# A change to a kernel

A Trainium2 kernel in raw Bass. Each change is traced through the code before it is run; then its result is given, and at the end why.

## The inputs

From the reference program:

~~~python
D_MODEL = 1024
BATCH = 1
SEQ = 256
DEPTH = 2
N_MIXERS = 2
N_GLA_LAYERS = (DEPTH + 1) // 2
N_ATTN_LAYERS = DEPTH // 2
GRID_W = 64
GLA_HEADS = 4
GLA_KEY_DIM = D_MODEL // 2
GLA_VAL_DIM = D_MODEL
GLA_DK = GLA_KEY_DIM // GLA_HEADS
GLA_DV = GLA_VAL_DIM // GLA_HEADS
GLA_GATE_RANK = 16
GLA_GATE_NORMALIZER = 16.0
GLA_CHUNK = 64
GLA_IN_DIM = 2 * GLA_KEY_DIM + 2 * GLA_VAL_DIM + 2 * GLA_GATE_RANK
ATTN_HEAD_DIM = 128
ATTN_Q_HEADS = D_MODEL // ATTN_HEAD_DIM
ATTN_KV_HEADS = 2
ATTN_GROUP = ATTN_Q_HEADS // ATTN_KV_HEADS
ATTN_QKV_DIM = (ATTN_Q_HEADS + 2 * ATTN_KV_HEADS) * ATTN_HEAD_DIM
QUERY_BLOCK = 128
ROPE_THETA = 10000.0
ROPE_PAIRS_PER_AXIS = ATTN_HEAD_DIM // 4
D_FF = 2816
CONV_WIDTH = 3
NORM_EPS = 1e-6
DEPTH_2 = 1
D_CONV = 1024
CONV_WIDTH_2 = 31
RWKV_HEAD = 64
RWKV_HEADS = D_MODEL // RWKV_HEAD
D_RWKV = RWKV_HEADS * RWKV_HEAD
DECAY_LORA = 64
AAA_LORA = 64
TS_WIDTH = 3 * D_RWKV + DECAY_LORA + AAA_LORA
RMS_EPS = 1e-6
LN_EPS = 1e-5
def setup_inputs(seed=0):
    out = dict(first_inputs(seed))
    for name, value in second_inputs(seed + 1).items():
        if name != "x":
            out[name + "_2"] = value
    return out
def setup_inputs(seed=0):
    import zlib
    import numpy as np
    out = dict(_drawn_inputs(seed))
    spreads = {}
    factors = {'norm_mix': 4.296,
     'norm_ffn': 5.729,
     'gla_b_gate_f': 2.891,
     'gla_b_gate_b': 2.954,
     'gla_norm': 8.0,
     'attn_q_norm': 23.378,
     'attn_k_norm': 28.658,
     'ffn_b_conv': 5.969,
     'ada_b_2': 8.0,
     'norm_g_2': 3.24,
     'conv_b_2': 64.0,
     'conv_ln_g_2': 64.0,
     'conv_ln_b_2': 64.0,
     'rwkv_w2_2': 64.0,
     'rwkv_a0_2': 8.0,
     'rwkv_a2_2': 3.282,
     'rwkv_k_k_2': 64.0,
     'rwkv_k_a_2': 8.0,
     'rwkv_gn_g_2': 52.12,
     'rwkv_gn_b_2': 64.0}
    for name, (base, spread) in spreads.items():
        noise = np.random.default_rng([zlib.crc32(name.encode()), seed]).standard_normal(out[name].shape)
        drawn = base * np.exp(spread * noise) if base else spread * noise
        out[name] = __import__('jax').numpy.asarray(drawn.astype(out[name].dtype))
    for name, factor in factors.items():
        out[name] = (out[name] * factor).astype(out[name].dtype)
    return out
~~~

## The kernel

This version passes the check below. Parts that the changes do not touch are left out, as marked.

~~~python
from contextlib import ExitStack
import numpy as np
import concourse.bass as bass
from concourse import mybir
F32 = mybir.dt.float32
F32R = mybir.dt.float32r
I32 = mybir.dt.int32
ALU = mybir.AluOpType
ACT = mybir.ActivationFunctionType
AX_X = mybir.AxisListType.X
P = 128
D = 1024
T = 256
KT = D // P
FF = 2816
FI = FF // 256
CH = 64
NC = T // CH
GH_ = 4
QH, KVH = 8, 2
RING = 3
# ... lines 22 to 27 left out
N_GIN = 0
N_GOUT = N_GIN + 12
# ... lines 30 to 56 left out
def bank_of(n):
    if N_GIN + 8 <= n < N_GOUT:
        return 1
    if N_AOUT <= n < N_F1:
        return 5 + (n - N_AOUT) % RING
    if N_ROUT <= n < N_ROUT + 2:
        return 4 + n - N_ROUT
    return n % RING if n < N_L3 else n % 2
# ... lines 65 to 104 left out
    src = s % CH
# ... lines 106 to 109 left out
        lo, hi = (a, b) if lev == 0 else (b, a)
        m = (a // (2 * h) == b // (2 * h)) & (lo // h % 2 == 0) & (hi // h % 2 == 1)
        dst = c.view(np.int32) if lev == 0 else c
# ... lines 113 to 119 left out
        self.eng, self.sem, self.n, self.turn = eng, sem, 0, None
    def done(self, ins):
        ins.then_inc(self.sem, 1)
        self.n += 1
# ... lines 124 to 128 left out
    def step(self, ins):
        self.done(ins)
        self.all()
    def enter(self, i, per):
        self.turn, self.first = (i, per), self.n
# ... lines 134 to 137 left out
def program(nc, a, out):
    with ExitStack() as ctx:
        def sb(name, shape, dt=F32):
            return ctx.enter_context(nc.sbuf_tensor(name, shape, dt))[:]
        sems = {}
        def sem(name):
            if name not in sems:
                sems[name] = ctx.enter_context(nc.semaphore(name))
            return sems[name]
        X = sb("x", [P, KT, T])
        HF = sb("hf", [P, KT, T])
        xh_at = nc.sbuf_base + -nc.sbuf_base % 32
        XH, XL = sb("xh", [P, KT, T], F32R), sb("xl", [P, KT, T], F32R)
        XB = nc.alloc_sbuf_tensor_at("x_returned", [P, KT, T], F32, offset=xh_at)[:]
        pair_at = nc.sbuf_base + -nc.sbuf_base % 32
        PAIR = sb("pair_tiles", [P, 16, T])
        GH = nc.alloc_sbuf_tensor_at("gh", [P, KT, T], F32R, offset=pair_at)[:]
        GL = nc.alloc_sbuf_tensor_at("gl", [P, KT, T], F32R, offset=pair_at + KT * T * 4)[:]
        RAW = sb("raw", [P, RING, KT, BW])
        WH = sb("wh", [P, RING, KT, BW], F32R)
        WL = sb("wl", [P, RING, KT, BW], F32R)
        big_at = nc.sbuf_base + -nc.sbuf_base % 32
# ... lines 160 to 166 stand in the diff
                                                    offset=big_at + (tile + KT * j) * T * 4)[:]
                            for j, part in enumerate(("hi", "lo"))]
            else:
                EARLY[i] = EARLY[1]
        V = sb("vecs", [P, NV])
        C = sb("consts", [P, NCST])
        U = sb("u", [P, 2, 2, T + 2])
        RS = sb("rs", [P, T])
        small = sb("small", [P, 64])
# ... lines 176 to 179 left out
        eps_rms, eps_ln, eps_gn, half_ln = (C[:, NCST - 4 + j:NCST - 3 + j] for j in range(4))
        PS = [ctx.enter_context(nc.psum_tensor(f"bank{i}", [P, 512], F32))[:] for i in range(4)]
# ... lines 182 to 184 left out
        def cst(name):
            return C[:, CC[name][0]:CC[name][1]]
        def vec(name, j=0, n=1):
            return V[:, COL[name] + j:COL[name] + j + n]
        ident, ones, blk, rot = cst("ident"), cst("ones"), cst("blk"), cst("rot")
        def big(j, n=KT):
            return BIG[:, j, 0:n, :]
        BT = BIG[:, :, :, :].rearrange("p j k t -> p (j k) t")
# ... lines 193 to 197 left out
        w_hi_ready, w_lo_ready, block_done = sem("w_hi_ready"), sem("w_lo_ready"), sem("block_done")
        evacuated = sem("evacuated")
        out_added = sem("out_added")
        consts_landed = sem("consts_landed")
        def split_hi(act, n, i=0):
            act.wait_ge(raw_landed[n % RING], 16 * (n // RING + 1) + 16 * i)
            if n >= RING:
                act.wait_ge(block_done, n - RING + 1 + RING * i)
            nc.scalar.activation(WH[:, n % RING, :, :], RAW[:, n % RING, :, :], ACT.Copy)\
                .then_inc(w_hi_ready, 1)
# ... lines 208 to 211 left out
        def load(sp, n, src, i=0):
            if n >= RING:
                sp.wait_ge(w_lo_ready, n - RING + 1 + RING * i)
            dst = RAW[:, n % RING, :, :]
            if len(src.shape) == 4:
                dst = dst.rearrange("p (k c) n -> p k c n", k=2)
            sp.dma_start(dst, src).then_inc(raw_landed[n % RING], 16)
# ... lines 219 to 226 left out
        def split_lo_half(dve, n, half):
# ... lines 228 to 230 left out
            ins = nc.vector.tensor_tensor(WL[:, n % RING, ks, :], RAW[:, n % RING, ks, :],
# ... lines 232 to 234 left out
        def cols(w, c0):
            return w[:, c0:c0 + BW].rearrange("(k p) n -> p k n", p=P)
        def three(ps, wh, wl, xh, xl, start, stop, moving_weights=False):
            if moving_weights:
                nc.tensor.matmul(ps, xh, wh, start=start, stop=False)
                nc.tensor.matmul(ps, xh, wl, start=False, stop=False)
                return nc.tensor.matmul(ps, xl, wh, start=False, stop=stop)
            nc.tensor.matmul(ps, wh, xh, start=start, stop=False)
            nc.tensor.matmul(ps, wh, xl, start=False, stop=False)
            return nc.tensor.matmul(ps, wl, xh, start=False, stop=stop)
        def product(pe, n, bank, xh, xl, i=0, moving_weights=False, ready=None, between_halves=None):
            pe.wait_ge(w_lo_ready, n + 1 + RING * i)
            s = n % RING
            for m in range(2):
                ps = PS[bank][:, m * T:(m + 1) * T]
                ms = slice(m * P, (m + 1) * P)
                if m and between_halves:
                    between_halves()
                for k in range(KT):
                    if ready and m == 0:
                        ready(k)
                    if moving_weights:
                        last = three(ps, WH[:, s, k, :], WL[:, s, k, :], xh[:, k, ms], xl[:, k, ms],
                                     k == 0, k == KT - 1, True)
                    else:
                        last = three(ps, WH[:, s, k, ms], WL[:, s, k, ms], xh[:, k, :], xl[:, k, :],
                                     k == 0, k == KT - 1)
            last.then_inc(block_done, 1)
        E_GIN = 0
# ... lines 264 to 266 left out
        E_L3 = E_F1 + 2 * FI
# ... lines 268 to 288 stand in the diff
            columns(a["gla_w_in"], N_GIN + 1, BW, 11)
            columns(a["gla_w_out"], N_GOUT, 0, 4)
# ... lines 291 to 321 left out
                    sp.wait_ge(sem("normed"), 20)
# ... lines 323 to 331 left out
        Q, K = tiles(0, 4), tiles(4, 4)
        VT = BIG[:, 1, :, :].rearrange("p (a b) t -> p a (b t)", a=2)
        SG = tiles(16, 8)
        LA = tiles(24, 8)
        QD, KI, KE = tiles(32, 8), tiles(40, 8), tiles(48, 8)
        TMP8 = tiles(56, 8)
        OT = tiles(56, 8)
# ... lines 339 to 342 left out
        ATTS = [ATT, HF[:, 6, :].rearrange("p (a t) -> p a t", a=2)]
# ... lines 344 to 350 stand in the diff
            bank, at = [(5, 0), (7, 0), (5, 1), (7, 1), (6, 0), (2, 0)][q]
# ... lines 352 to 356 left out
        QK_AT = (8, 0, 2, 4, 6)
# ... lines 358 to 392 left out
        sc_col = small[:, 0:8]
# ... lines 394 to 401 stand in the diff
                pool.dma_start(ada_ring[k % 2], ada_v[:, k, :]).then_inc(sem(f"ada_landed{k % 2}"), 16)
        between = {}
# ... lines 404 to 407 left out
        def put_blocks(s, names, last=24):
# ... lines 409 to 435 left out
        def _(pe):
            def sums(i):
                for g in range(4):
                    pe.wait_ge(sem("squares_ready"), 4 * i + g + 1)
                    for k in (2 * g, 2 * g + 1):
                        last = nc.tensor.matmul(PS[3][:, 0:T], ones, HF[:, k, :], start=k == 0, stop=k == KT - 1)
                last.then_inc(sem("square_sums"), 1)
            def early_product(i, n, bank):
                eh, el = EARLY[i]
                pe.wait_ge(w_lo_ready, n + 1)
                s = n % RING
# ... lines 447 to 453 stand in the diff
                            pe.wait_ge(sem("squares_ready"), 4 * i + k // 2 + 1)
                            for kk in (k - 1, k):
                                summed = nc.tensor.matmul(PS[3][:, 0:T], ones, HF[:, kk, :], start=kk == 0,
                                                          stop=kk == KT - 1)
                            if k == KT - 1:
                                summed.then_inc(sem("square_sums"), 1)
                last.then_inc(block_done, 1)
            def out_projection(n0, a0, xh, xl, ready=None):
                for j in range(4):
                    if j >= RING:
                        pe.wait_ge(out_added, a0 + j - RING + 1)
                    product(pe, n0 + j, bank_of(n0 + j), xh, xl, ready=None if j else ready)
# ... lines 466 to 469 left out
                        pe.wait_ge(sem("rms_split"), 4 * (2 * layer + 1) + k // 2 + 1)
# ... lines 471 to 512 left out
            def ada(k):
                pe.wait_ge(sem(f"ada_landed{k % 2}"), 16 * (k // 2 + 1))
                if k == 0:
                    pe.wait_ge(sem("silu_c_ready"), 1)
                    pe.wait_ge(sem("rstd_ready"), 2)
                scaled = sc_col[:, k:k + 1].broadcast_to([P, 32])
                for j in range(6):
                    q = 32 * (j % 4)
# ... lines 521 to 549 stand in the diff
                for d in range(2):
                    for tt in range(2):
                        ts = slice(tt * P, (tt + 1) * P)
                        last = nc.tensor.matmul(PS[3][:, (2 * d + tt) * P:(2 * d + tt + 1) * P],
                                                KI[:, 4 * d + h, ts], QD[:, 4 * d + h, ts], start=True, stop=True)
                last.then_inc(sem("att_scores"), 1)
# ... lines 556 to 565 left out
                    pe.wait_ge(sem("states_ready"), h)
# ... lines 567 to 579 left out
                    pe.wait_ge(sem("gla_out_taken"), h)
                pe.wait_ge(sem("att_masked"), h + 1)
                pe.wait_ge(sem("states_ready"), h + 1)
# ... lines 583 to 597 left out
            def gla_gate(j, m):
                n = N_GIN + 8 + j
                if m == 0:
                    pe.wait_ge(w_lo_ready, n + 1)
                    pe.wait_ge(evacuated, E_GIN + 8 + j)
                for k in range(KT):
                    last = three(PS[1][:, m * T:(m + 1) * T], WH[:, n % RING, k, m * P:(m + 1) * P],
                                 WL[:, n % RING, k, m * P:(m + 1) * P], XH[:, k, :], XL[:, k, :],
# ... lines 606 to 634 stand in the diff
                if k % 2 == 0:
                    pe.wait_ge(sem("rms_split"), 8 + k // 2 + 1)
# ... lines 637 to 656 left out
                    pe.wait_ge(sem("rstd_ready"), 3)
# ... lines 658 to 774 left out
                        pe.wait_ge(sem("rms_split"), 16 + k // 2 + 1)
# ... lines 776 to 998 left out
            def out_last(n):
                pe.wait_ge(w_lo_ready, n + 1)
                bank_freed(n)
                for m in range(2):
                    for k in range(KT):
                        ps, wh, wl, xh, xl = operands(n, m, k)
                        last = three(OUT_LAST[m], wh, wl, xh, xl, k == 0, k == KT - 1)
# ... lines 1006 to 1012 stand in the diff
# ... lines 1013 to 1021 left out
        def _(act):
            ch = Chain(act, sem("act_steps"))
            def ck(ap):
                return ap.rearrange("p (c t) -> p c t", c=NC)
            def logs_and_exps():
                nc.scalar.preload_act_table_set("natural_log_exp_and_others")
            def rsqrt(dst, sums, scale, eps, name):
                ch.step(nc.scalar.activation(dst, sums, ACT.Ln, scale=scale, bias=eps))
                nc.scalar.activation(dst, dst, ACT.Exp, scale=-0.5).then_inc(sem(name), 1)
            def squares(i, src=X):
                for g in range(4):
                    if i:
                        act.wait_ge(sem("x_ready"), 4 * (i - 1) + g + 1)
                    nc.scalar.activation(HF[:, 2 * g:2 * g + 2, :], src[:, 2 * g:2 * g + 2, :], ACT.Square)\
                        .then_inc(sem("squares_ready"), 1)
            def early(i, w):
                for g in range(4):
                    act.wait_ge(sem("x_ready"), 4 * (i - 1) + g + 1)
                    for k in (2 * g, 2 * g + 1):
                        ins = nc.scalar.activation(EARLY[i][0][:, k, :], X[:, k, :], ACT.Identity, scale=vec(*w(k)))
                    ins.then_inc(sem("early_hi"), 1)
                    nc.scalar.activation(HF[:, 2 * g:2 * g + 2, :], X[:, 2 * g:2 * g + 2, :], ACT.Square)\
                        .then_inc(sem("squares_ready"), 1)
            def norm_split(i, last=False, then=None):
                logs_and_exps()
                act.wait_ge(sem("square_sums"), i + 1)
                rsqrt(RS, PS[3][:, 0:T], 1.0 / D, eps_rms, "rstd_ready")
                if last:
                    return
                if then is not None:
                    split_hi(act, then)
                for g in range(4):
                    act.wait_ge(sem("normed"), 4 * i + g + 1)
                    nc.scalar.activation(XH[:, 2 * g:2 * g + 2, :], HF[:, 2 * g:2 * g + 2, :], ACT.Copy)\
                        .then_inc(sem("rms_hi"), 1)
            def take(n, j, e0, dst, func=ACT.Copy, scale=1.0):
                if n + 2 < N_END:
                    split_hi(act, n + 2)
                act.wait_ge(block_done, n + 1)
                src = PS[bank_of(n)][:, :].rearrange("p (m t) -> p m t", m=2)
                nc.scalar.activation(dst, src, func, scale=scale).then_inc(evacuated, 1)
# ... lines 1063 to 1072 left out
            def mlp(layer, n0):
# ... lines 1074 to 1089 left out
                with act.Fori(0, FI - 1) as i:
# ... lines 1091 to 1097 left out
                    split_hi(act, n0 + 6, i)
                hidden_hi(g0, FI - 1)
# ... lines 1100 to 1140 stand in the diff
                    act.wait_ge(sem("gla_decayed"), 1)
# ... lines 1142 to 1173 stand in the diff
            mlp(0, N_F0)
            act.wait_ge(sem("ada_summed"), KT)
            nc.scalar.activation(ada_rows[0], PS[2][:, :], ACT.Copy).then_inc(sem("ada_rows_ready"), 1)
            nc.scalar.activation(ada_rows[1][0:64, :], PS[3][0:64, :], ACT.Copy).then_inc(sem("ada_rows_ready"), 1)
# ... lines 1178 to 1444 left out
            split_hi_whole(N_OUT + 2)
# ... lines 1446 to 1453 stand in the diff
                .then_inc(sem("x_weighted"), 1)
            act.wait_ge(sem("square_sums"), 6)
            rsqrt(RS, PS[3][:, 0:T], 1.0 / D, eps_rms, "rstd_ready")
        @block.vector
        def _(dve):
            ch = Chain(dve, sem("dve_steps"))
# ... lines 1460 to 1466 stand in the diff
                    dve.wait_ge(sem("rms_hi"), 4 * i + g + 1)
                    v.tensor_tensor(XL[:, gs, :], HF[:, gs, :], XH[:, gs, :].bitcast(F32), ALU.subtract)\
                        .then_inc(sem("rms_split"), 1)
                for g in range(4):
                    for k in (2 * g, 2 * g + 1):
                        ins = v.scalar_tensor_tensor(HF[:, k, :], src[:, k, :], vec(*w(k)), RS[:, :], ALU.mult, ALU.mult)
                    if modulate:
                        ch.step(ins)
                        for k in (2 * g, 2 * g + 1):
# ... lines 1476 to 1483 stand in the diff
                        between()
# ... lines 1485 to 1491 stand in the diff
                                                 ALU.mult, ALU.subtract)
                ins.then_inc(sem("early_split"), 1)
            def times_rstd(dst, bank):
                v.tensor_tensor(dst, PS[bank][:, :].rearrange("p (m t) -> p m t", m=2),
                                spread(RS.unsqueeze(1), [P, 2, T]), ALU.mult).then_inc(evacuated, 1)
            def lo(n):
                if n < N_END:
                    split_lo(dve, n)
# ... lines 1500 to 1508 left out
                    dve.sem_inc(sem("x_ready"), 1)
# ... lines 1510 to 1515 left out
            def mlp(layer, n0, e0, early=None):
# ... lines 1517 to 1563 left out
                for q in range(4):
# ... lines 1565 to 1569 left out
                    v.tensor_tensor(x, x, PS[4 + q][:, :].rearrange("p (m t) -> p m t", m=2), ALU.add)\
                        .then_inc(sem("x_ready"), 1)
                    if early and q:
# ... lines 1573 to 1615 stand in the diff
# ... lines 1616 to 1625 left out
            def states(h):
# ... lines 1627 to 1633 left out
                for j in range(1, 3):
# ... lines 1635 to 1637 left out
                    ins = v.scalar_tensor_tensor(sbk[:, j, :], sbk[:, j - 1, :], decay(1, 3 - j), kv_piece(3 + j),
# ... lines 1639 to 1641 left out
                ins.then_inc(sem("states_ready"), 1)
            masked(0)
            for h in range(GH_):
                if h >= 2:
                    dve.wait_ge(sem("gla_out_summed"), h - 1)
# ... lines 1647 to 1668 stand in the diff
            second_mix = lambda k: ("norm_mix", 8 + k)
            mlp(0, N_F0, E_F0, (2, second_mix))
            def first_keys():
                dve.wait_ge(block_done, N_QKV + 1)
# ... lines 1673 to 1676 left out
            def qk_norm(*groups):
                for e in groups:
                    gs = slice(QK_AT[e], QK_AT[e] + 2)
# ... lines 1680 to 1847 left out
                    ch.done(v.tensor_tensor_scan(CUM, cst("scan"), SIG, 0.0, ALU.mult, ALU.add))
# ... lines 1849 to 1966 left out
            for j in range(4):
# ... lines 1968 to 1970 left out
                for m in range(2):
# ... lines 1972 to 1974 left out
# ... lines 1975 to 1983 stand in the diff
            for g in range(4):
                gs = slice(2 * g, 2 * g + 2)
# ... lines 1986 to 2012 left out
~~~

## The check

Each version is built for the chip and then run in the instruction-level simulator with its race detector on. The run must end, and the outputs must be finite and agree with the reference within bounds. A version can fail by a data race, a semaphore race, a deadlock, NaN or inf, wrong values, a read of memory that it has not written, or a refusal by the build. The simulator fills memory that was never written with NaN and refuses most reads of bytes that still belong to an earlier tile. The race detector takes semaphore waits and drains, with what follows from them, as order. Queue order serves between TensorE's matmuls and transposes, except in the row-tile case below; on another engine it does not order a compute instruction's write after an earlier compute instruction's read, whatever the distance. It also counts as data races, when nothing orders them, two engines on one PSUM bank and 32-partition quadrant, reads included; two matmuls from different row tiles of one tiling mode into one bank and quadrant; and two Pool instructions in which different Q7 cores both read or both write the same 16 partitions, the cores being counted from each operand's start partition. A wait on an engine's compute instruction covers its earlier compute instructions. Most reads of SBUF or PSUM bytes last written under another tensor's name are refused, padding included.

## Change 1, to the kernel above

~~~diff
--- before.py
+++ after.py
@@ -160,7 +160,7 @@
         BIG = sb("big", [P, 8, KT, T])
         CYH, CYL, YH = (nc.alloc_sbuf_tensor_at(name, [P, KT, T], F32R, offset=big_at + tile * T * 4)[:]
                         for name, tile in (("conv_y_hi", 55), ("conv_y_lo", 32), ("rwkv_y_hi", 8)))
-        EARLY = {}
+        EARLY = {0: [GH, GL]}
         for i, tile in ((1, 0), (2, 44), (3, 0)):
             if i < 3:
                 EARLY[i] = [nc.alloc_sbuf_tensor_at(f"early_{part}{i}", [P, KT, T], F32R,
@@ -268,21 +268,18 @@
         def taken(n):
             return E_L3 + n - N_L3 + 1
         w_r = sb("w_r", [P, KT, 32])
-        w_up = BT[0:16, 48:52, :].rearrange("p (d a) t -> p d (a t)", d=2)
+        w_up = BT[0:32, 48:52, :].rearrange("p (d a) t -> p d (a t)", d=2)
         w_lora = BT[:, 24:28, :].rearrange("p a (b c) -> p (a b) c", c=128)
         w2a2 = BT[:, 28:32, :].rearrange("p a b -> p (a b)")
         w_in = a["w_in_2"]
         block = ctx.enter_context(nc.Block())
         @block.sync
         def _(sp):
-            sp.dma_start(X[:, :, :], a["x"]).then_inc(sem("x_landed"), 16)
+            sp.dma_start(V[:, :], a["vecs"]).then_inc(sem("vecs_landed"), 16)
+            for g in range(4):
+                sp.dma_start(X[:, 2 * g:2 * g + 2, :], a["x"][:, 2 * g:2 * g + 2, :]).then_inc(sem(f"x_landed{g}"), 16)
+            load(sp, N_GIN, cols(a["gla_w_in"], 0))
             sp.dma_start(C[:, :], a["consts"]).then_inc(consts_landed, 16)
-            sp.dma_start(V[:, :], a["vecs"]).then_inc(consts_landed, 16)
-            load(sp, N_GIN, cols(a["gla_w_in"], 0))
-            sp.dma_start(w_r[:, :, :], a["gla_w_in"][:, 3072:3104].rearrange("(k p) n -> p k n", p=P))\
-                .then_inc(sem("rank_landed"), 16)
-            sp.dma_start(w_up[:, 0, :], a["gla_w_gate_up_f"]).then_inc(sem("rank_landed"), 16)
-            sp.dma_start(w_up[:, 1, :], a["gla_w_gate_up_b"]).then_inc(sem("rank_landed"), 16)
             def columns(w, n0, c0, count):
                 for j in range(count):
                     load(sp, n0 + j, cols(w, c0 + j * BW))
@@ -344,7 +341,7 @@
         GSQ = [HF[:, 2 * h:2 * h + 2, :] for h in range(3)] + [tiles(44, 2)]
         GRS = tiles(40, 4)
         DEC = small[:, 8:40]
-        R16 = U[0:16, 0, :, 1:T + 1]
+        R32 = U[0:32, 0, 0, 1:T + 1]
         CV, CG = tiles(32, 2), tiles(34, 2)
         SGT, HID = tiles(36, 2), tiles(38, 2)
         def kv_piece(q):
@@ -394,8 +391,13 @@
         ada_v = a["ada_w_2"].rearrange("(k p) n -> p k n", p=P)
         @block.gpsimd
         def _(pool):
+            pool.dma_start(w_r[:, :, :], a["gla_w_in"][:, 3072:3104].rearrange("(k p) n -> p k n", p=P))\
+                .then_inc(sem("rank_landed"), 16)
+            pool.wait_ge(sem("u_zeroed"), 1)
+            pool.dma_start(w_up[0:16, 0, :], a["gla_w_gate_up_f"]).then_inc(sem("rank_landed"), 16)
+            pool.dma_start(w_up[16:32, 1, :], a["gla_w_gate_up_b"]).then_inc(sem("rank_landed"), 16)
             pool.wait_ge(sem("rms_split"), 4)
-            pool.wait_ge(sem("gla_out_split"), 2)
+            pool.wait_ge(sem("gla_out_split"), GH_)
             for k in range(KT):
                 if k >= 2:
                     pool.wait_ge(sem("ada_summed"), k - 1)
@@ -447,7 +449,7 @@
                 for m in range(2):
                     for k in range(KT):
                         if m == 0 and k % 2 == 0:
-                            pe.wait_ge(sem("early_split"), 4 * (i - 1) + k // 2 + 1)
+                            pe.wait_ge(sem("early_split"), 4 * i + k // 2 + 1)
                         last = three(PS[bank][:, m * T:(m + 1) * T], WH[:, s, k, m * P:(m + 1) * P],
                                      WL[:, s, k, m * P:(m + 1) * P], eh[:, k, :], el[:, k, :], k == 0, k == KT - 1)
                         if m == 0 and k % 2:
@@ -521,29 +523,38 @@
                     last = nc.tensor.matmul(PS[2 + j // 4][q:q + 32, :], scaled, ada_ring[k % 2][:, j * 512:(j + 1) * 512],
                                             start=k == 0, stop=k == KT - 1, skip_group_check=True)
                 last.then_inc(sem("ada_summed"), 1)
-            pe.wait_ge(consts_landed, 32)
-            sums(0)
+            def start_product(n):
+                eh, el = EARLY[0]
+                pe.wait_ge(w_lo_ready, n + 1)
+                for m in range(2):
+                    ms = slice(m * P, (m + 1) * P)
+                    for k in range(KT):
+                        last = three(PS[bank_of(n)][:, m * T:(m + 1) * T], WH[:, n % RING, k, ms],
+                                     WL[:, n % RING, k, ms], eh[:, k, :], el[:, k, :], k == 0, k == KT - 1)
+                last.then_inc(block_done, 1)
             def normed_tile(k):
                 if k % 2 == 0:
                     pe.wait_ge(sem("rms_split"), k // 2 + 1)
-            product(pe, N_GIN, 0, XH, XL, ready=normed_tile)
-            pe.wait_ge(sem("rank_landed"), 48)
-            for d in range(2):
-                for k in range(KT):
-                    last = nc.tensor.matmul(PS[3][0:16, d * T:(d + 1) * T], w_r[:, k, 16 * d:16 * d + 16],
-                                            HF[:, k, :], start=k == 0, stop=k == KT - 1)
+            pe.wait_ge(consts_landed, 16)
+            sums(0)
+            pe.wait_ge(sem("rank_weighted"), 1)
+            for k in range(KT):
+                last = nc.tensor.matmul(PS[3][0:32, T:2 * T], w_r[:, k, :], X[:, k, :], start=k == 0, stop=k == KT - 1)
             last.then_inc(sem("rank_rows"), 1)
-            product(pe, N_GIN + 1, 1, XH, XL)
+            pe.wait_ge(sem("early_split"), 4)
+            start_product(N_GIN)
             pe.wait_ge(sem("rank_rows_taken"), 1)
             for d in range(2):
                 for h in range(GH_):
                     last = nc.tensor.matmul(PS[4 + 2 * d + h // 2][:, (h % 2) * T:(h % 2 + 1) * T],
-                                            w_up[:, d, h * P:(h + 1) * P], R16[:, d, :], start=True, stop=True)
-            last.then_inc(sem("gate_logits"), 1)
+                                            w_up[:, d, h * P:(h + 1) * P], R32, start=True, stop=True)
+                last.then_inc(sem("gate_logits"), 1)
+            start_product(N_GIN + 1)
             for j in range(2, 8):
                 if j >= RING:
                     pe.wait_ge(evacuated, E_GIN + j - RING + 1)
-                product(pe, N_GIN + j, bank_of(N_GIN + j), XH, XL, moving_weights=j >= 4)
+                product(pe, N_GIN + j, bank_of(N_GIN + j), XH, XL, moving_weights=j >= 4,
+                        ready=normed_tile if j == 2 else None)
             def gla_scores(h):
                 if h:
                     pe.wait_ge(sem("att_masked"), h)
@@ -606,29 +617,55 @@
                                  k == 0, k == KT - 1)
                 if m:
                     last.then_inc(block_done, 1)
-            def gla_sums(pair):
-                pe.wait_ge(sem("gla_squares"), 2 * pair + 2)
-                for h in (2 * pair, 2 * pair + 1):
-                    for v in range(2):
-                        last = nc.tensor.matmul(PS[5 + pair][:, (h % 2) * T:(h % 2 + 1) * T], ones,
-                                                GSQ[h][:, v, :], start=v == 0, stop=v == 1)
+            def gla_sums(h):
+                pe.wait_ge(sem("gla_squares"), h + 1)
+                for v in range(2):
+                    last = nc.tensor.matmul(PS[6 if h % 2 == 0 else 2][:, T:2 * T], ones, GSQ[h][:, v, :],
+                                            start=v == 0, stop=v == 1)
                 last.then_inc(sem("gla_square_sums"), 1)
+            def gla_out_part(j, first, last):
+                n = N_GOUT + j
+                if first == 0:
+                    pe.wait_ge(w_lo_ready, n + 1)
+                for k in range(first, last):
+                    if k % 2 == 0:
+                        pe.wait_ge(sem("gla_out_split"), k // 2 + 1)
+                    for m in range(2):
+                        ms = slice(m * P, (m + 1) * P)
+                        ps, wh, wl = PS[bank_of(n)][:, m * T:(m + 1) * T], WH[:, n % RING, k, ms], WL[:, n % RING, k, ms]
+                        nc.tensor.matmul(ps, wh, GH[:, k, :], start=k == 0 and m == 0, stop=False, skip_group_check=True)
+                        nc.tensor.matmul(ps, wh, GL[:, k, :], start=False, stop=False, skip_group_check=True)
+                        done = nc.tensor.matmul(ps, wl, GH[:, k, :], start=False, stop=k == KT - 1,
+                                                skip_group_check=True)
+                if last == KT:
+                    done.then_inc(block_done, 1)
             pe.wait_ge(sem("gla_decayed"), 1)
             pe.wait_ge(evacuated, E_GIN + 8)
             gla_scores(0)
             for h in range(GH_):
                 gla_gate(h, 0)
+                if h == GH_ - 1:
+                    pe.wait_ge(sem("gla_rstd"), 2)
                 gla_states(h)
                 if h + 1 < GH_:
                     gla_scores(h + 1)
                 gla_gate(h, 1)
-                if h == GH_ - 1:
-                    pe.wait_ge(sem("states_ready"), GH_)
-                    gla_sums(0)
+                if h >= 2:
+                    pe.wait_ge(sem("states_ready"), h + 1)
+                    for hh in ((0, 1), (2,))[h - 2]:
+                        gla_sums(hh)
                 gla_out(h)
-            gla_sums(1)
-            out_projection(N_GOUT, 0, GH, GL,
-                           lambda k: k % 4 == 0 and pe.wait_ge(sem("gla_out_split"), k // 4 + 1))
+            pe.wait_ge(evacuated, E_GIN + 12)
+            gla_out_part(1, 0, 4)
+            gla_sums(3)
+            gla_out_part(1, 4, 6)
+            pe.wait_ge(sem("gla_out_taken"), GH_)
+            gla_out_part(0, 0, 6)
+            gla_out_part(0, 6, 8)
+            gla_out_part(1, 6, 8)
+            product(pe, N_GOUT + 2, bank_of(N_GOUT + 2), GH, GL)
+            pe.wait_ge(out_added, 1)
+            product(pe, N_GOUT + 3, bank_of(N_GOUT + 3), GH, GL)
             mlp(0, N_F0, E_F0)
             pe.wait_ge(sem("ada_rows_ready"), 2)
             def qk_ready(k):
@@ -1006,7 +1043,7 @@
                     last.then_inc(sem("out_last"), 1)
             def final_sums():
                 for k in range(KT):
-                    pe.wait_ge(sem("final_squares"), k + 1)
+                    pe.wait_ge(sem("squares_ready"), 20 + k + 1)
                     last = nc.tensor.matmul(PS[3][:, 0:T], ones, HF[:, k, :], start=k == 0, stop=k == KT - 1)
                 last.then_inc(sem("square_sums"), 1)
             for j in range(2):
@@ -1100,41 +1137,76 @@
                 act.wait_ge(block_done, n0 + 3 * FI - 1)
                 hidden_copy(g0, FI - 1, n0)
                 split_hi(act, n0 + 3 * FI + 1)
-            act.wait_ge(sem("x_landed"), 16)
-            squares(0)
-            act.wait_ge(consts_landed, 32)
-            norm_split(0, then=0)
-            split_hi(act, 1)
-            nc.scalar.activation(small[:, 0:8], vec("c_2", 0, 8), ACT.Silu).then_inc(sem("silu_c_ready"), 1)
-            take(N_GIN, 0, E_GIN, Q[:, 0:2, :], scale=float(P) ** -0.5)
-            act.wait_ge(sem("rank_rows"), 1)
-            nc.scalar.activation(R16, PS[3][0:16, :].rearrange("p (d t) -> p d t", d=2), ACT.Copy)\
-                .then_inc(sem("rank_rows_taken"), 1)
-            take(N_GIN + 1, 1, E_GIN, Q[:, 2:4, :], scale=float(P) ** -0.5)
-            act.wait_ge(sem("gate_logits"), 1)
+            logs_and_exps()
+            act.wait_ge(sem("vecs_landed"), 16)
+            for g in range(4):
+                act.wait_ge(sem(f"x_landed{g}"), 16)
+                for k in (2 * g, 2 * g + 1):
+                    ins = nc.scalar.activation(EARLY[0][0][:, k, :], X[:, k, :], ACT.Identity,
+                                               scale=vec("norm_mix", k))
+                ins.then_inc(sem("early_hi"), 1)
+                if g >= 2:
+                    for gg in (2 * g - 4, 2 * g - 3):
+                        nc.scalar.activation(HF[:, 2 * gg:2 * gg + 2, :], X[:, 2 * gg:2 * gg + 2, :], ACT.Square)\
+                            .then_inc(sem("squares_ready"), 1)
+            split_hi(act, N_GIN)
+            act.wait_ge(consts_landed, 16)
+            act.wait_ge(sem("square_sums"), 1)
+            rsqrt(RS, PS[3][:, 0:T], 1.0 / D, eps_rms, "rstd_ready")
+            split_hi(act, N_GIN + 1)
+            def normed_hi(g):
+                act.wait_ge(sem("normed"), g + 1)
+                nc.scalar.activation(XH[:, 2 * g:2 * g + 2, :], HF[:, 2 * g:2 * g + 2, :], ACT.Copy)\
+                    .then_inc(sem("rms_hi"), 1)
+            normed_hi(0)
+            normed_hi(1)
+            split_hi(act, N_GIN + 2)
+            normed_hi(2)
+            normed_hi(3)
+            split_hi(act, N_GIN + 3)
+            def log_terms(d):
+                ds = slice(4 * d, 4 * d + 4)
+                ch.step(nc.scalar.activation(TMP8[:, ds, :], LA[:, ds, :], ACT.Abs))
+                ch.step(nc.scalar.activation(TMP8[:, ds, :], TMP8[:, ds, :], ACT.Exp, scale=-1.0))
+                nc.scalar.activation(TMP8[:, ds, :], TMP8[:, ds, :], ACT.Ln, bias=1.0).then_inc(sem("softplus_ready"), 1)
             for d in range(2):
+                act.wait_ge(sem("gate_logits"), d + 1)
                 name = "gla_b_gate_b" if d else "gla_b_gate_f"
                 for h in range(GH_):
                     last = nc.scalar.activation(LA[:, 4 * d + h, :], PS[4 + 2 * d + h // 2][:, (h % 2) * T:(h % 2 + 1) * T],
                                                 ACT.Identity, bias=vec(name, h))
-            logs_and_exps()
-            ch.step(last)
-            ch.step(nc.scalar.activation(TMP8, LA, ACT.Abs))
-            ch.step(nc.scalar.activation(TMP8, TMP8, ACT.Exp, scale=-1.0))
-            nc.scalar.activation(TMP8, TMP8, ACT.Ln, bias=1.0).then_inc(sem("softplus_ready"), 1)
-            for j in range(2):
-                take(N_GIN + 2 + j, j, E_GIN, K[:, 2 * j:2 * j + 2, :])
-            act.wait_ge(sem("gla_sums_ready"), 1)
-            nc.scalar.activation(QD, HF, ACT.Exp, scale=1.0 / 16).then_inc(sem("gla_exps"), 1)
-            nc.scalar.activation(KI, HF, ACT.Exp, scale=-1.0 / 16).then_inc(sem("gla_exps"), 1)
-            nc.scalar.activation(DEC[:, 0:16].rearrange("p (h c) -> p h c", c=NC),
-                                 HF[:, 0:4, CH - 1:T:CH], ACT.Exp, scale=1.0 / 16)
-            nc.scalar.activation(DEC[:, 16:32].rearrange("p (h c) -> p h c", c=NC),
-                                 HF[:, 4:8, 0:T:CH], ACT.Exp, scale=1.0 / 16)
-            act.wait_ge(sem("gla_to_end"), 1)
-            nc.scalar.activation(KE, KE, ACT.Exp, scale=1.0 / 16).then_inc(sem("gla_exps"), 1)
+                ch.step(last)
+                log_terms(d)
+            split_hi(act, N_GIN + 4)
+            def keys_taken(j):
+                n = N_GIN + 2 + j
+                act.wait_ge(evacuated, E_GIN + 2 + j)
+                act.wait_ge(block_done, n + 1)
+                nc.scalar.activation(K[:, 2 * j:2 * j + 2, :], PS[bank_of(n)][:, :].rearrange("p (m t) -> p m t", m=2),
+                                     ACT.Copy).then_inc(evacuated, 1)
+            def decays(d):
+                ds = slice(4 * d, 4 * d + 4)
+                act.wait_ge(sem("gla_sums_ready"), d + 1)
+                nc.scalar.activation(QD[:, ds, :], HF[:, ds, :], ACT.Exp, scale=1.0 / 16).then_inc(sem("gla_exps"), 1)
+                nc.scalar.activation(KI[:, ds, :], HF[:, ds, :], ACT.Exp, scale=-1.0 / 16).then_inc(sem("gla_exps"), 1)
+                ends = HF[:, 4:8, 0:T:CH] if d else HF[:, 0:4, CH - 1:T:CH]
+                nc.scalar.activation(DEC[:, 16 * d:16 * d + 16].rearrange("p (h c) -> p h c", c=NC), ends, ACT.Exp,
+                                     scale=1.0 / 16)
+                nc.scalar.activation(KE[:, ds, :], KE[:, ds, :], ACT.Exp, scale=1.0 / 16).then_inc(sem("gla_exps"), 1)
+            keys_taken(0)
+            split_hi(act, N_GIN + 5)
+            decays(0)
+            keys_taken(1)
+            split_hi(act, N_GIN + 6)
+            decays(1)
             for j in range(4):
-                take(N_GIN + 4 + j, j, E_GIN, VT[:, :, j * 256:(j + 1) * 256])
+                n = N_GIN + 4 + j
+                act.wait_ge(block_done, n + 1)
+                nc.scalar.activation(VT[:, :, j * 256:(j + 1) * 256],
+                                     PS[bank_of(n)][:, :].rearrange("p (m t) -> p m t", m=2), ACT.Copy)\
+                    .then_inc(evacuated, 1)
+                if j < 3:
+                    split_hi(act, n + 3)
             def turn_taken(h):
                 act.wait_ge(sem("ke_turned"), h + 1)
                 if h < 2:
@@ -1142,32 +1214,38 @@
                 else:
                     act.wait_ge(sem("chunk_kv"), h - 1)
                 nc.scalar.activation(KET[h % 2], PS[4][:, :], ACT.Copy).then_inc(sem("ket_taken"), 1)
+            def turned_rstd(h):
+                act.wait_ge(sem("gla_square_sums"), h + 1)
+                rsqrt(GRS[:, h, :], PS[6 if h % 2 == 0 else 2][:, T:2 * T], 1.0 / 256, eps_rms, "gla_rstd")
+            def gated_hi(h):
+                act.wait_ge(sem("gla_out_normed"), h + 1)
+                nc.scalar.activation(GH[:, 2 * h:2 * h + 2, :], OT[:, 2 * h:2 * h + 2, :], ACT.Copy)\
+                    .then_inc(sem("gla_out_hi"), 1)
             turn_taken(0)
             for h in range(GH_):
                 split_hi(act, N_GIN + 10 + h)
                 if h + 1 < GH_:
                     turn_taken(h + 1)
                 n = N_GIN + 8 + h
+                if h == GH_ - 1:
+                    gated_hi(0)
+                    gated_hi(1)
                 act.wait_ge(block_done, n + 1)
                 nc.scalar.activation(SG[:, 2 * h:2 * h + 2, :], PS[1][:, :].rearrange("p (m t) -> p m t", m=2),
                                      ACT.Silu).then_inc(evacuated, 1)
+                if h == 0:
+                    nc.scalar.activation(small[:, 0:8], vec("c_2", 0, 8), ACT.Silu).then_inc(sem("silu_c_ready"), 1)
+                if h >= 2:
+                    logs_and_exps()
+                    for hh in ((0, 1), (2,))[h - 2]:
+                        turned_rstd(hh)
                 act.wait_ge(sem("gla_out_summed"), h + 1)
-                nc.scalar.activation(OT[:, 2 * h:2 * h + 2, :], PS[0][:, :].rearrange("p (v t) -> p v t", v=2),
-                                     ACT.Copy).then_inc(sem("gla_out_taken"), 1)
-                if h == GH_ - 1:
-                    act.wait_ge(sem("att_scores"), GH_)
-                o = OT[:, 2 * h:2 * h + 2, :]
-                act.wait_ge(sem("gla_out_taken"), h + 1)
+                o = PS[0][:, :].rearrange("p (v t) -> p v t", v=2)
                 nc.scalar.activation(GSQ[h], o, ACT.Square).then_inc(sem("gla_squares"), 1)
-            logs_and_exps()
-            for q in range(2):
-                act.wait_ge(sem("gla_square_sums"), q + 1)
-                rsqrt(GRS[:, 2 * q:2 * q + 2, :], PS[5 + q][:, :].rearrange("p (m t) -> p m t", m=2), 1.0 / 256,
-                      eps_rms, "gla_rstd")
-            for q in range(2):
-                act.wait_ge(sem("gla_out_normed"), q + 1)
-                nc.scalar.activation(GH[:, 4 * q:4 * q + 4, :], OT[:, 4 * q:4 * q + 4, :], ACT.Copy)\
-                    .then_inc(sem("gla_out_hi"), 1)
+                nc.scalar.activation(OT[:, 2 * h:2 * h + 2, :], o, ACT.Copy).then_inc(sem("gla_out_taken"), 1)
+            gated_hi(2)
+            turned_rstd(3)
+            gated_hi(3)
             split_for_projection(N_GOUT)
             early(1, lambda k: ("norm_ffn", k))
             norm_split(1)
@@ -1446,8 +1524,8 @@
             split_hi_whole(N_OUT + 3)
             logs_and_exps()
             for k in range(KT):
-                act.wait_ge(sem("x_final"), k + 1)
-                nc.scalar.activation(HF[:, k, :], XB[:, k, :], ACT.Square).then_inc(sem("final_squares"), 1)
+                act.wait_ge(sem("x_ready"), 16 + k + 1)
+                nc.scalar.activation(HF[:, k, :], XB[:, k, :], ACT.Square).then_inc(sem("squares_ready"), 1)
                 if k < KT - 1:
                     nc.scalar.activation(XB[:, k, :], XB[:, k, :], ACT.Identity, scale=vec("final_g_2", k))
             nc.scalar.activation(XB[:, KT - 1, :], XB[:, KT - 1, :], ACT.Identity, scale=vec("final_g_2", KT - 1))\
@@ -1460,7 +1538,7 @@
             v = nc.vector
             def spread(ap, shape):
                 return ap.broadcast_to(shape)
-            def norm(i, w, modulate=False, last=False, src=X, first_weights=False, between=None):
+            def norm(i, w, modulate=False, last=False, src=X, between=None):
                 dve.wait_ge(sem("rstd_ready"), i + 1)
                 def low(g):
                     gs = slice(2 * g, 2 * g + 2)
@@ -1476,8 +1554,6 @@
                             ins = v.tensor_scalar(HF[:, k, :], HF[:, k, :], mod[:, 24 + k:25 + k], mod[:, k:k + 1],
                                                   ALU.mult, ALU.add)
                     ins.then_inc(sem("normed"), 1)
-                    if g == 1 and first_weights:
-                        lo(0)
                     if g and not last:
                         low(g - 1)
                     if between and g == 1:
@@ -1485,7 +1561,7 @@
                 if not last:
                     low(3)
             def early_low(i, g, w):
-                dve.wait_ge(sem("early_hi"), 4 * (i - 1) + g + 1)
+                dve.wait_ge(sem("early_hi"), 4 * i + g + 1)
                 eh, el = EARLY[i]
                 for k in (2 * g, 2 * g + 1):
                     ins = v.scalar_tensor_tensor(el[:, k, :], X[:, k, :], vec(*w(k)), eh[:, k, :].bitcast(F32),
@@ -1573,43 +1649,93 @@
                         early_low(early[0], q - 1, early[1])
                 if early:
                     early_low(early[0], 3, early[1])
+            ch.done(v.memset(w_up, 0.0))
             ch.done(v.memset(ATT[:, :, :], 0.0))
             ch.done(v.memset(U[:, :, :, 0:1], 0.0))
             ch.step(v.memset(U[:, :, :, T + 1:T + 2], 0.0))
             dve.sem_inc(sem("u_zeroed"), 1)
-            dve.wait_ge(consts_landed, 32)
-            dve.wait_ge(sem("x_landed"), 16)
-            norm(0, lambda k: ("norm_mix", k), first_weights=True)
-            for n in range(1, 4):
-                lo(n)
-            dve.wait_ge(sem("softplus_ready"), 1)
-            ch.step(v.scalar_tensor_tensor(LA, LA, 0.0, TMP8, ALU.min, ALU.subtract))
+            dve.wait_ge(sem("vecs_landed"), 16)
+            eh, el = EARLY[0]
+            for g in range(4):
+                dve.wait_ge(sem("early_hi"), g + 1)
+                for k in (2 * g, 2 * g + 1):
+                    ins = v.scalar_tensor_tensor(el[:, k, :], X[:, k, :], vec("norm_mix", k), eh[:, k, :].bitcast(F32),
+                                                 ALU.mult, ALU.subtract)
+                ins.then_inc(sem("early_split"), 1)
+            lo(N_GIN)
+            dve.wait_ge(sem("rank_landed"), 48)
+            v.tensor_tensor(w_r[:, :, :], w_r[:, :, :], spread(vec("norm_mix", 0, KT).unsqueeze(2), [P, KT, 32]),
+                            ALU.mult).then_inc(sem("rank_weighted"), 1)
+            dve.wait_ge(sem("rstd_ready"), 1)
+            def normed_pair(g):
+                for k in (2 * g, 2 * g + 1):
+                    ins = v.scalar_tensor_tensor(HF[:, k, :], X[:, k, :], vec("norm_mix", k), RS[:, :], ALU.mult, ALU.mult)
+                ins.then_inc(sem("normed"), 1)
+            def normed_low(g):
+                gs = slice(2 * g, 2 * g + 2)
+                dve.wait_ge(sem("rms_hi"), g + 1)
+                v.tensor_tensor(XL[:, gs, :], HF[:, gs, :], XH[:, gs, :].bitcast(F32), ALU.subtract)\
+                    .then_inc(sem("rms_split"), 1)
+            def queries(j):
+                n = N_GIN + j
+                dve.wait_ge(block_done, n + 1)
+                v.scalar_tensor_tensor(Q[:, 2 * j:2 * j + 2, :], PS[bank_of(n)][:, :].rearrange("p (m t) -> p m t", m=2),
+                                       float(P) ** -0.5, spread(RS.unsqueeze(1), [P, 2, T]), ALU.mult, ALU.mult)\
+                    .then_inc(evacuated, 1)
+            normed_pair(0)
             dve.wait_ge(sem("rank_rows"), 1)
-            for t in range(8):
-                ins = v.tensor_tensor_scan(HF[:, t, :], cst("scan"), LA[:, t, :], 0.0, ALU.mult, ALU.add)
-            ch.step(ins)
-            lo(4)
+            v.tensor_tensor(R32, PS[3][0:32, T:2 * T], RS[0:32, :], ALU.mult).then_inc(sem("rank_rows_taken"), 1)
+            normed_pair(1)
+            lo(N_GIN + 1)
+            normed_low(0)
+            normed_pair(2)
+            normed_low(1)
+            normed_pair(3)
+            queries(0)
+            normed_low(2)
+            normed_low(3)
+            lo(N_GIN + 2)
+            dve.wait_ge(consts_landed, 16)
             def chunks(ap):
                 return ap.rearrange("p k (c t) -> p (k c) t", t=CH)
-            hf, hb = chunks(HF[:, 0:4, :]), chunks(HF[:, 4:8, :])
             shape = [P, 16, CH]
-            ch.step(v.tensor_tensor(chunks(TMP8[:, 0:4, :]), spread(hb[:, :, CH - 1:CH], shape), hb, ALU.subtract))
-            ins = v.tensor_tensor(HF[:, 4:8, :], TMP8[:, 0:4, :], LA[:, 4:8, :], ALU.add)
-            ins.then_inc(sem("gla_sums_ready"), 1)
-            dve.wait_ge(sem("gla_sums_ready"), 1)
-            v.tensor_tensor(chunks(KE[:, 0:4, :]), spread(hf[:, :, CH - 1:CH], shape), hf, ALU.subtract)
+            def log_sums(d):
+                ds = slice(4 * d, 4 * d + 4)
+                dve.wait_ge(sem("softplus_ready"), d + 1)
+                ch.step(v.scalar_tensor_tensor(LA[:, ds, :], LA[:, ds, :], 0.0, TMP8[:, ds, :], ALU.min, ALU.subtract))
+                for t in range(4 * d, 4 * d + 4):
+                    ins = v.tensor_tensor_scan(HF[:, t, :], cst("scan"), LA[:, t, :], 0.0, ALU.mult, ALU.add)
+                ch.step(ins)
+            lo(N_GIN + 3)
+            log_sums(0)
+            hf = chunks(HF[:, 0:4, :])
+            v.tensor_tensor(chunks(KE[:, 0:4, :]), spread(hf[:, :, CH - 1:CH], shape), hf, ALU.subtract)\
+                .then_inc(sem("gla_sums_ready"), 1)
+            queries(1)
+            log_sums(1)
+            lo(N_GIN + 4)
+            hb = chunks(HF[:, 4:8, :])
+            ch.step(v.tensor_tensor(chunks(TMP8[:, 4:8, :]), spread(hb[:, :, CH - 1:CH], shape), hb, ALU.subtract))
+            ch.step(v.tensor_tensor(HF[:, 4:8, :], TMP8[:, 4:8, :], LA[:, 4:8, :], ALU.add))
             v.tensor_tensor(chunks(KE[:, 4:8, :]), spread(hb[:, :, 0:1], shape), hb, ALU.subtract)\
-                .then_inc(sem("gla_to_end"), 1)
-            lo(5)
+                .then_inc(sem("gla_sums_ready"), 1)
+            def decayed(d, e):
+                ds = slice(4 * d, 4 * d + 4)
+                dst, src = ((QD, Q), (KI, K), (KE, K))[e]
+                dve.wait_ge(sem("gla_exps"), 3 * d + e + 1)
+                return v.tensor_tensor(dst[:, ds, :], dst[:, ds, :], src, ALU.mult)
+            lo(N_GIN + 5)
+            decayed(0, 0)
             dve.wait_ge(evacuated, E_GIN + 4)
-            for e, (dst, src) in enumerate(((QD, Q), (KI, K), (KE, K))):
-                dve.wait_ge(sem("gla_exps"), e + 1)
-                for d in range(2):
-                    ins = v.tensor_tensor(dst[:, 4 * d:4 * d + 4, :], dst[:, 4 * d:4 * d + 4, :], src, ALU.mult)
-            ins.then_inc(sem("gla_decayed"), 1)
+            decayed(0, 1)
+            decayed(0, 2)
+            lo(N_GIN + 6)
+            decayed(1, 0)
+            decayed(1, 1)
+            decayed(1, 2).then_inc(sem("gla_decayed"), 1)
             dve.wait_ge(sem("gla_decayed"), 1)
             ch.done(v.memset(ATTS[1], 0.0))
-            for n in range(6, 10):
+            for n in range(N_GIN + 7, N_GIN + 10):
                 lo(n)
             def masked(h):
                 dve.wait_ge(sem("att_scores"), h + 1)
@@ -1647,22 +1773,31 @@
                 states(h)
                 if h + 1 < GH_:
                     masked(h + 1)
-                lo(N_GIN + 10 + h)
-            oh = OT.rearrange("p (h w) t -> p h w t", w=2)
-            for q in range(2):
-                qs = slice(4 * q, 4 * q + 4)
-                dve.wait_ge(sem("gla_rstd"), q + 1)
+                    lo(N_GIN + 10 + h)
+            def out_normed(h):
+                hs = slice(2 * h, 2 * h + 2)
+                dve.wait_ge(evacuated, E_GIN + 8 + h + 1)
+                dve.wait_ge(sem("gla_out_taken"), h + 1)
+                dve.wait_ge(sem("gla_rstd"), h + 1)
                 for w in range(2):
-                    o = oh[:, 2 * q:2 * q + 2, w, :]
-                    ins = v.scalar_tensor_tensor(o, o, vec("gla_norm", w), GRS[:, 2 * q:2 * q + 2, :],
-                                                 ALU.mult, ALU.mult)
+                    o = OT[:, 2 * h + w, :]
+                    ins = v.scalar_tensor_tensor(o, o, vec("gla_norm", w), GRS[:, h, :], ALU.mult, ALU.mult)
                 ch.step(ins)
-                v.tensor_tensor(OT[:, qs, :], OT[:, qs, :], SG[:, qs, :], ALU.mult).then_inc(sem("gla_out_normed"), 1)
-            for q in range(2):
-                qs = slice(4 * q, 4 * q + 4)
-                dve.wait_ge(sem("gla_out_hi"), q + 1)
-                v.tensor_tensor(GL[:, qs, :], OT[:, qs, :], GH[:, qs, :].bitcast(F32), ALU.subtract)\
+                v.tensor_tensor(OT[:, hs, :], OT[:, hs, :], SG[:, hs, :], ALU.mult).then_inc(sem("gla_out_normed"), 1)
+            def out_low(h):
+                hs = slice(2 * h, 2 * h + 2)
+                dve.wait_ge(sem("gla_out_hi"), h + 1)
+                v.tensor_tensor(GL[:, hs, :], OT[:, hs, :], GH[:, hs, :].bitcast(F32), ALU.subtract)\
                     .then_inc(sem("gla_out_split"), 1)
+            out_normed(0)
+            out_normed(1)
+            lo(N_GOUT + 1)
+            out_low(0)
+            out_low(1)
+            out_normed(2)
+            out_low(2)
+            out_normed(3)
+            out_low(3)
             first_ffn = lambda k: ("norm_ffn", k)
             add_projection(N_GOUT, 0, X, (1, first_ffn))
             norm(1, first_ffn, between=lambda: first_val(N_F0))
@@ -1975,9 +2110,9 @@
                     summed = OUT_LAST[m] if j == 3 else PS[bank_of(n)][:, m * T:(m + 1) * T]
                     ins = v.scalar_tensor_tensor(XB[:, k, :], summed, mod[:, 16 + k:17 + k], XB[:, k, :],
                                                  ALU.mult, ALU.add)
-                    ins.then_inc(sem("x_final"), 1)
+                    ins.then_inc(sem("x_ready"), 1)
                 if j < 2:
-                    dve.wait_ge(sem("x_final"), 2 * j + 2)
+                    dve.wait_ge(sem("x_ready"), 16 + 2 * j + 2)
                     dve.sem_inc(out_added, 1)
             dve.wait_ge(sem("x_weighted"), 1)
             dve.wait_ge(sem("rstd_ready"), 6)
~~~

### Trace

1. The hunks in order, without judgement.
- `EARLY = {0: [GH, GL]}`: the pair buffer gets a first use.
- `w_up` becomes 32 partitions of `BT` tiles 48 to 51. The sync queue loads `V` (`vecs_landed`), X in four parts (`x_landed0` to `x_landed3`), the first weights, then `C`. `consts_landed` now ends at 16.
- `R16` becomes `R32 = U[0:32, 0, 0, 1:T + 1]`.
- Pool loads `w_r` and both halves of `w_up` (`rank_landed`, 48 in all), and `gla_out_split` is awaited to 4.
- `early_product` counts from `4 * i`.
- PE start: `sums(0)`, rank rows into `PS[3][0:32, T:2 * T]`, `start_product` 0 and 1, gate logits in two signals.
- PE GLA tail: `gla_sums` per head in banks 6 and 2, `gla_out_part`.
- `final_squares` and `x_final` fold into `squares_ready` and `x_ready`.
- ACT: early split, squares, the rstd, then logs and decays per direction; per-head norm in the GLA tail.
- DVE: memset of `w_up`, early low halves, `rank_weighted`, normalisation, `log_sums(d)`, `decayed(d, e)`, per-head output.

2. X, V and the early split. ACT waits `vecs_landed` 16 and `x_landed{g}` 16 before each pair. DVE reads X after `early_hi` g+1, which follows those waits on ACT. The squares run at g=2 for pairs 0 and 1, and at g=3 for pairs 2 and 3, giving `squares_ready` 4; `sums(0)` asks 1 to 4. `early_hi` and `early_split` reach 4 at start, and the i=1 use waits from `4 * i` + 1 = 5. The counts agree.

3. Is `w_up` fully written before PE reads it? DVE memsets it, then `ch.step` waits for the chain and `sem_inc(sem("u_zeroed"), 1)` follows. Pool waits `u_zeroed` 1 and loads partitions 0:16 of d=0 and 16:32 of d=1. DVE waits `rank_landed` 48, the sum of all three DMAs, so the shared semaphore is read only at its full value. PE follows through `rank_weighted`. The zero halves make one 32-row contraction equal to the 16-row one. This closes.

4. Rank rows without the norm. PE multiplies raw X by `w_r * norm_mix`, and DVE multiplies the result by `RS[0:32, :]` into `R32`. The norm is a per-token factor, so the algebra holds. DVE waits `rstd_ready` 1 and `rank_rows` 1 first.

5. Bank 3 between `sums(0)` and the rank rows. PE issues:
`sums(0)` into `PS[3][:, 0:T]`, incrementing `square_sums` to 1;
`pe.wait_ge(sem("rank_weighted"), 1)`;
eight matmuls into `PS[3][0:32, T:2 * T]`.
ACT issues `act.wait_ge(sem("square_sums"), 1)` and then `rsqrt(RS, PS[3][:, 0:T], ...)`, whose Ln reads bank 3 on all four quadrants. The columns differ, but bank 3, partitions 0 to 31 are common. The Trainium skill's PSUM page states that two engines on one bank and quadrant collide, disjoint columns included.
Does any wait put the rank matmuls after that Ln? Their only new wait is `rank_weighted`.

6. What `rank_weighted` carries. DVE issues in order the early low halves (`early_hi` 1 to 4), `lo(N_GIN)`, `dve.wait_ge(sem("rank_landed"), 48)`, the `w_r` multiply incrementing `rank_weighted`, and only then `dve.wait_ge(sem("rstd_ready"), 1)`.
ACT's instructions that DVE could have waited for by then are the early highs and `split_hi(act, N_GIN)`; both stand before the Ln in ACT's order. A wait on them does not cover a later instruction. Pool's `rank_landed` follows `u_zeroed`, not the Ln. `split_lo` is left out, yet the `w_hi_ready` increment for block 0 precedes the Ln, and block 1's split stands after it.
PE's earlier waits are `consts_landed` 16 and `squares_ready`, none of them after the Ln. Therefore ACT's read of bank 3 and PE's writes to its first quadrant are unordered. On a typical run `rank_weighted` may already stand at 1 when `sums(0)` ends, so the first rank matmul follows at once while ACT starts its Ln.

7. Did the former code have this order? It ran rank rows after `product(..., ready=normed_tile)`, whose `rms_split` wait comes after `rstd_ready`. That product was replaced and moved, and the order went with it. The data in columns 0:T survives `start=True`, since only the written bits are cleared, but the collision does not depend on the data.

8. A second place: `w_up` shares tiles with `KE`. `KE = ... tiles(48, 8)`, so `KE[:, 0:4, :]` is tiles 48 to 51, the same bytes as `w_up` (`BT[0:32, 48:52, :]`). PE now increments `gate_logits` after d=0, then four more matmuls read `w_up[:, 1, ...]`, tiles 50 and 51. ACT waits `gate_logits` 1, runs `log_terms(0)` and sets `softplus_ready` 1. DVE waits `softplus_ready` 1 in `log_sums(0)` and then writes `chunks(KE[:, 0:4, :])`.
Could another wait cover the second half? `queries(0)` needs `block_done` 1, which precedes the gate matmuls. `queries(1)`, which needs `block_done` 2, comes after the `KE` write. `lo(N_GIN + 3)` rests on ACT's `split_hi` of block 3, which waits `block_done` 1. Nothing printed orders that write after `gate_logits` 2. This is a second unordered pair, although in time the d=1 matmuls would likely finish well before the logs and scans.

9. HF reuse. `normed_low` reads HF and `log_sums(0)` later writes HF tiles 0 to 3 on the same engine. The `ch.step` before the scans waits on a later DVE instruction, which covers the earlier reads. ACT's reads of HF for XH are covered by `rms_hi`. PE's reads in `sums(0)` are covered by `rstd_ready`. This closes.

10. Progress at the start. `split_hi(act, N_GIN + 2)` needs no block; `split_hi(act, N_GIN + 3)` needs `block_done` 1, from `start_product(N_GIN)`, which needs `early_split` 4 and `w_lo_ready` 1, both already issued. `start_product(N_GIN + 1)` needs `lo(N_GIN + 1)`, ahead of DVE's `queries(0)`. PE's `rank_rows_taken` needs `normed_pair(0)` and the rstd, neither of which waits for a later PE item. No cycle appears.

11. GLA tail. Head 0 to 2 sums run after `states_ready` and head 3's after `evacuated` E_GIN+12. `gla_out_part(0, ...)` goes to `bank_of(N_GOUT)` after `gla_out_taken` 4, since bank 0 carried the outputs. `gla_sums(3)` writes bank 2 columns T:2T after head 1's rstd read, covered by `gla_rstd` 2 awaited before `gla_states(3)`. `bank_of(N_GOUT + j)` depends on the left-out numbering only through known constants: N_GOUT = 12 gives banks 0, 1, 2, 0. `product(N_GOUT + 2)` on bank 2 needs the `gla_sums(3)` read, which is covered by `gla_out_split` 4. This part closes.

12. Weighing. The bank 3 collision in steps 5 and 6 comes first: ACT's Ln and PE's rank matmuls share bank 3, quadrant 0, with no wait between them, within the opening of the kernel. The `KE` over `w_up` write in step 8 is a later fault of the same kind. Values and progress look sound in the printed lines. The forecast is a data race, reported on bank 3.

Verdict before the run: it fails with a data race (chance of passing: 6 in 100).

### Result

The version failed with a data race.

~~~text
PsumBankConflict: PSUM bank conflict (core 0): Activation READ(bank3) and the earlier PE WRITE(bank3) both use PSUM bank 3, partitions 0-31, and nothing orders them: the earlier instruction is PE instruction #16 and engine Activation is only synchronized with PE instructions through #8.
Prior Instruction I-360 :  PE Matmult out=[dt.float32@bank3_set+256:[[512, 32], [1, 256]]] in=[dt.float32@x_set+1792:[[2048, 128], [1, 256]], dt.float32@w_r_set+224:[[256, 128], [1, 32]]] start_tensor_calc=False stop_tensor_calc=True tile_size=(128, 32) tile_position=(0, 0)  update:S[rank_rows]++1
Current Instruction I-8935 : ACT Activation wait:S[square_sums]>=1 out=[dt.float32@rs_set:[[256, 128], [1, 256]]] in=[dt.float32@bank3_set:[[512, 128], [1, 256]], dt.float32@consts_set+2048:[[2052, 128], [1, 1]], 0.0009765625, 0] func=ActivationFunctionType.Ln  update:S[act_steps]++1
~~~

## Trying a fix

Steps 5 and 6 found this: the Ln behind `square_sums` reads bank 3, partitions 0-31, unordered with PE #16, the last rank matmul; Activation knows PE only through #8. PE needs `rstd_ready` 1. Step 8's `KE` write likewise needs `gate_logits` 2.

~~~diff
--- before.py
+++ after.py
@@ -539,4 +539,5 @@
             sums(0)
             pe.wait_ge(sem("rank_weighted"), 1)
+            pe.wait_ge(sem("rstd_ready"), 1)
             for k in range(KT):
                 last = nc.tensor.matmul(PS[3][0:32, T:2 * T], w_r[:, k, :], X[:, k, :], start=k == 0, stop=k == KT - 1)
@@ -1710,4 +1711,5 @@
             log_sums(0)
             hf = chunks(HF[:, 0:4, :])
+            dve.wait_ge(sem("gate_logits"), 2)
             v.tensor_tensor(chunks(KE[:, 0:4, :]), spread(hf[:, :, CH - 1:CH], shape), hf, ALU.subtract)\
                 .then_inc(sem("gla_sums_ready"), 1)
~~~

`rstd_ready` 1 follows the Ln through its chained Exp, so the rank matmuls come after the bank 3 read; the Exp needs only `sums(0)`, already issued. `gate_logits` 2 puts the `KE` write after the last `w_up` read, and PE reaches it once `rank_rows_taken` is set, earlier in DVE order. No count changes and no cycle appears. The remaining risk is a hidden fault in the reworked GLA tail or in left-out lines. Chance of passing: 80 in 100.

The patched version passed the check.

The pass confirms that PE's wait for `rstd_ready` removes the reported conflict. It cures the fault and keeps the change, giving up overlap of the rank matmuls with the Ln and Exp. The `gate_logits` wait mends step 8's place; neither hunk was run alone, and no chip run was made. "needs only `sums(0)`" is too narrow: before the Exp, ACT also waits for loads, among them the first weights in `split_hi(act, N_GIN)` and `consts_landed` 16; of PE's work it needs only `sums(0)`.

## Why change 1 failed

The deciding rule is in the check's text and the Trainium skill's PSUM page: two engines may not use one bank and quadrant at once, reads included, even at different columns.

Before the change, the rank matmuls followed `product(pe, N_GIN, 0, XH, XL, ready=normed_tile)`, whose `rms_split` waits come after the rstd.

A chip would be exposed too: that page says a collision raises an error and colliding reads mostly return wrong data.

The trace in hindsight. Steps 5 and 6 decided it: the bank and quadrant are shared, and `rank_weighted` is raised before DVE waits for the rstd.

Step 8's second fault holds in the printed lines: `w_up[:, 1, ...]` is tiles 50 and 51, inside `KE[:, 0:4, :]`, tiles 48 to 51. The patched version adds the wait for both gate signals before that write. The failing run stopped earlier, so no run reported this pair.

Step 6's "may already stand at 1" is a guess about timing. Step 11 rests partly on left-out lines, among them parts of `gla_states` and the values of `N_AOUT`, `N_ROUT` and `N_L3` in `bank_of`, so its "only through known constants" is too strong. The patched version leaves that tail unchanged and passes.

To carry over. When a PSUM access is moved ahead of a wait that ordered it after another engine's PSUM read or write, recheck it by bank and quadrant, not by columns. Where one completion signal is split into two, check what still waits for the second half before the shared bytes are overwritten.
